# A change to a kernel

A Trainium2 kernel in raw Bass. Each change is traced through the code before it is run; then its result is given, and at the end why.

## The inputs

From the reference program:

~~~python
D_MODEL = 1024
BATCH = 1
SEQ = 1024
DEPTH = 1
DSA_HEADS = D_MODEL // 128
DSA_HEAD_DIM = 64
DSA_LATENT = D_MODEL // 8
IDX_HEADS = 4
IDX_DIM = 32
TOPK_MAX = 256
DIFF_HEADS = D_MODEL // 256
DIFF_QK_DIM = 64
DIFF_V_DIM = 2 * DIFF_QK_DIM
DSA_OUT = DSA_HEADS * DSA_HEAD_DIM
DIFF_OUT = DIFF_HEADS * DIFF_V_DIM
MIX_WIDTH = DSA_OUT + DIFF_OUT
IN_SPLITS = (DSA_HEADS * DSA_HEAD_DIM,
             DSA_LATENT,
             IDX_HEADS * IDX_DIM,
             IDX_DIM,
             IDX_HEADS,
             DIFF_HEADS * 2 * DIFF_QK_DIM,
             DIFF_HEADS * 2 * DIFF_QK_DIM,
             DIFF_HEADS * DIFF_V_DIM)
IN_WIDTH = sum(IN_SPLITS)
Q_BLOCK = 128
N_GROUPS = 4
EXPERTS_PER_GROUP = 8
N_EXPERTS = N_GROUPS * EXPERTS_PER_GROUP
EXPERT_TOPK = 2
D_EXPERT = D_MODEL // 4
EPS = 1e-6
kernel_name = "hybrid_dsa_diffattn_hmoe_block"
_drawn_inputs = setup_inputs
def setup_inputs(seed: int = 0) -> dict:
    key = jax.random.key(seed)
    ks = jax.random.split(key, 26)
    f32 = jnp.float32
    D = D_MODEL
    def nrm(k, shape, std):
        return jax.random.normal(k, shape, f32) * std
    def gain(k, shape):
        return 1.0 + 0.05 * jax.random.normal(k, shape, f32)
    return {
        "x": nrm(ks[0], (BATCH, SEQ, D), 1.0),
        "c": nrm(ks[1], (BATCH, D), 1.0),
        "w_ada": nrm(ks[2], (DEPTH, D, 6 * D), 0.5 * D ** -0.5),
        "b_ada": nrm(ks[3], (DEPTH, 6 * D), 0.02),
        "g_attn": gain(ks[4], (DEPTH, D)),
        "w_in": nrm(ks[5], (DEPTH, D, IN_WIDTH), D ** -0.5),
        "g_kv": gain(ks[6], (DEPTH, DSA_LATENT)),
        "w_uk": nrm(ks[7], (DEPTH, DSA_HEADS, DSA_LATENT, DSA_HEAD_DIM), DSA_LATENT ** -0.5),
        "w_uv": nrm(ks[8], (DEPTH, DSA_HEADS, DSA_LATENT, DSA_HEAD_DIM), DSA_LATENT ** -0.5),
        "lam_q1": nrm(ks[9], (DEPTH, DIFF_QK_DIM), 0.1),
        "lam_k1": nrm(ks[10], (DEPTH, DIFF_QK_DIM), 0.1),
        "lam_q2": nrm(ks[11], (DEPTH, DIFF_QK_DIM), 0.1),
        "lam_k2": nrm(ks[12], (DEPTH, DIFF_QK_DIM), 0.1),
        "g_sub": gain(ks[13], (DEPTH, DIFF_V_DIM)),
        "w_out": nrm(ks[14], (DEPTH, MIX_WIDTH, D), MIX_WIDTH ** -0.5),
        "g_moe": gain(ks[15], (DEPTH, D)),
        "w_group": nrm(ks[16], (DEPTH, D, N_GROUPS), D ** -0.5),
        "b_group": nrm(ks[17], (DEPTH, N_GROUPS), 0.01),
        "w_router": nrm(ks[18], (DEPTH, D, N_EXPERTS), D ** -0.5),
        "b_router": nrm(ks[19], (DEPTH, N_EXPERTS), 0.01),
        "w_gate": nrm(ks[20], (DEPTH, N_EXPERTS, D, D_EXPERT), D ** -0.5),
        "w_up": nrm(ks[21], (DEPTH, N_EXPERTS, D, D_EXPERT), D ** -0.5),
        "w_down": nrm(ks[22], (DEPTH, N_EXPERTS, D_EXPERT, D), D_EXPERT ** -0.5),
        "g_final": gain(ks[23], (D,)),
    }
def setup_inputs(seed=0):
    import zlib
    import numpy as np
    out = dict(_drawn_inputs(seed))
    spreads = {}
    factors = {'g_kv': 7.386,
     'lam_q1': 8.0,
     'lam_k1': 8.0,
     'lam_k2': 43.744,
     'g_sub': 5.134,
     'g_moe': 3.457,
     'b_group': 8.0,
     'b_router': 8.0,
     'lam_q2': 8.0}
    for name, (base, spread) in spreads.items():
        noise = np.random.default_rng([zlib.crc32(name.encode()), seed]).standard_normal(out[name].shape)
        drawn = base * np.exp(spread * noise) if base else spread * noise
        out[name] = __import__('jax').numpy.asarray(drawn.astype(out[name].dtype))
    for name, factor in factors.items():
        out[name] = (out[name] * factor).astype(out[name].dtype)
    return out
~~~

## The kernel

This version passes the check below. Parts that the changes do not touch are left out, as marked.

~~~python
import math
from contextlib import ExitStack
import concourse.bass as bass
from concourse import mybir
F32 = mybir.dt.float32
I32 = mybir.dt.int32
U32 = mybir.dt.uint32
BF16 = mybir.dt.bfloat16
ALU = mybir.AluOpType
ACT = mybir.ActivationFunctionType
AX_X = mybir.AxisListType.X
P = 128
BANK = 512
# ... lines 14 to 37 left out
def hybrid_layer(nc, x, c, w_ada, b_ada, g_attn, w_in, g_kv, w_uk, w_uv, lam_q1, lam_k1, lam_q2, lam_k2,
                 g_sub, w_out, g_moe, w_group, b_group, w_router, b_router, w_gate, w_up, w_down, g_final, out):
    _, S, D = x.shape
    T = S // P
    KC = D // P
    _, NH, LAT, DH = w_uk.shape
# ... lines 44 to 46 left out
    NE = w_router.shape[2]
    EPG = NE // NG
    NR = NG + NE
# ... lines 50 to 56 left out
    NDIFF = DIFF // DV
    TOPK = min(256, S // 4)
    T0 = TOPK // P
    EPS = 1e-6
    LAM0 = 0.8 - 0.6 * math.exp(0.0)
    NEG = -1e30
# ... lines 63 to 69 stand in the diff
    NOV = 30
    SPILLED = 6
    EARLY = 4
    IN_X = 2
    CHUNKS = [a for a in SEQ for _ in range(CAPS[a])]
    NSTEP = len(CHUNKS) // 4
    NT = NSTEP + NOV
# ... lines 77 to 82 left out
    UNITS = 4
# ... lines 84 to 92 left out
    parts, last_use = [], {}
# ... lines 94 to 116 left out
    y_dram = nc.dram_tensor("expert_rows", [2 * S, D], F32, kind="Internal").ap()
    ctx = ExitStack()
    with ctx:
        def sb(name, shape, dt=F32):
            return ctx.enter_context(nc.sbuf_tensor(name, shape, dt))
        def sem(name):
            return ctx.enter_context(nc.semaphore(name))
# ... lines 124 to 136 left out
        HT = sb("HT", [P, KC, S])
        QKV = sb("QKV", [P, 6 * 4096])
        X = sb("X", [P, 8192])
        SC = sb("SC", [P, SCW])
        BIAS = sb("BIAS", [P, 3, S])
        W7 = sb("W7", [P, 4 * S])
        R = sb("R", [P, S])
        ident = sb("ident", [P, P])
        ones = sb("ones", [P, P])
        earlier = sb("earlier", [P, P])
# ... lines 147 to 160 left out
        cact32 = sb("cact32", [P, KC, 32])
# ... lines 162 to 165 left out
        ss = sb("ss", [P, 4 * T])
# ... lines 167 to 171 left out
        wgr = sb("wgr", [P, KC, NR])
# ... lines 173 to 182 left out
        logits = sb("logits", [P, T, NR])
# ... lines 184 to 190 left out
        ovi = sb("ovi", [P, NOV + 2], I32)
        PS = ctx.enter_context(nc.psum_tensor("PS", [P, 8, BANK], F32))
# ... lines 193 to 196 left out
        lst, dst_rows = (SC[:, 4 * S + NT * i:4 * S + NT * (i + 1)].bitcast(I32) for i in range(2))
# ... lines 198 to 205 left out
        XT = X[:, :].rearrange("p (t d) -> p t d", t=T)
# ... lines 207 to 217 left out
        HF = HT[:, :, :].rearrange("p k n -> p (k n)")
# ... lines 219 to 253 left out
        ranked, rank_ps, rank_read, runs = sem("ranked"), sem("rank_ps"), sem("rank_read"), sem("runs")
# ... lines 255 to 258 left out
        lam_ready, lam_exp, op_sb = sem("lam_ready"), sem("lam_exp"), sem("op_sb")
        cols_ps, cols_sb, cexp_done, cact_done = sem("cols_ps"), sem("cols_sb"), sem("cexp_done"), sem("cact_done")
        sq_done, rstd_done, xn_done = sem("sq_done"), sem("rstd_done"), sem("xn_done")
        rstd_lat, rstd_x2, rstd_out = 3, 3, 3 + T
# ... lines 263 to 274 left out
        dchain, sel_done = sem("dchain"), sem("sel_done")
# ... lines 276 to 280 left out
        act_in = sem("act_in")
# ... lines 282 to 287 left out
        oh_done, route_done = sem("oh_done"), sem("route_done")
        gu_in = [sem(f"gu_in{i}") for i in range(GUS)]
        dn_in = [sem(f"dn_in{i}") for i in range(DNS)]
        xg_in = [sem(f"xg_in{i}") for i in range(2)]
        y_out = [sem(f"y_out{i}") for i in range(2)]
# ... lines 293 to 299 stand in the diff
                 QKV[:, 12288:16384], SC[:, 0:4096]]
        dn_at = [QKV[:, 4096:6144], QKV[:, 10240:12288], QKV[:, 18432:20480], QKV[:, 16384:18432], X[:, 4096:6144],
                 X[:, 6144:8192], BIAS[:, 0:2, :].rearrange("p a n -> p (a n)")]
# ... lines 303 to 321 stand in the diff
        pairs = lat_v[:, 256:512]
        ovc = lat_v[:, 256:256 + 5 * NE].rearrange("p (a e) -> p a e", e=NE)
        chosen, tally = (BIAS[:, 0, T * NE * i:T * NE * (i + 1)].rearrange("p (t e) -> p t e", t=T) for i in range(2))
        em, fell, gk = BIAS[:, 0, 512:512 + NE], BIAS[:, 0, 544:544 + NE], BIAS[:, 0, 576:576 + NG]
        past_row, slot_row = BIAS[:, 0, 640:768], BIAS[:, 0, 768:896]
        iota_last, iota_128, iota_1 = gkv[:, :], gsub[:, 0:NOV + 1], gsub[:, 64:64 + NOV]
# ... lines 328 to 330 left out
        low_tok, high_tok = by_slot(R[:, 0:8 * NSTEP], NSTEP), by_slot(R[:, 160:160 + 16 * NSTEP], 2 * NSTEP)
# ... lines 332 to 337 left out
        weight_is = R[:, 160:160 + 24 * NSTEP].bitcast(BF16).rearrange("p (k t a n) -> p k t a n", k=2, t=T, a=3)
# ... lines 339 to 346 left out
        def gate_up_load(sp, e, b, halves=(0, 1)):
# ... lines 348 to 353 left out
        passed, tables_set = sem("passed"), sem("tables_set")
# ... lines 355 to 360 stand in the diff
            eng.sem_inc(passed, 1)
        block = ctx.enter_context(nc.Block())
        @block.sync
        def _(sp):
            sp.dma_start(vrows[0:MODC, :], b_ada[0, 0:2 * D].rearrange("(j p) -> j p", p=P)).then_inc(vec_in, 16)
            for i, v in enumerate((c, g_attn)):
# ... lines 367 to 379 left out
            def b_load(r):
                sp.dma_start(brow[:, r % 2, :], b_ada[:, BANK * (4 + r):BANK * (5 + r)]).then_inc(b_in[r % 2], 16)
# ... lines 382 to 408 left out
            for r in range(NROW):
# ... lines 410 to 413 left out
                sp.dma_start(mod_dram[:, BANK * r:BANK * (r + 1)], mrow[r % 4]).then_inc(row_out[r % 4], 16)
# ... lines 415 to 419 left out
            for i in range(4, HALVES // 2):
# ... lines 421 to 426 stand in the diff
                sp.wait_ge(row_out[i], 4 * NROW)
            for i, src in enumerate((mod_dram[0, D:2 * D], mod_dram[0, 2 * D:3 * D], g_moe[0])):
# ... lines 429 to 431 left out
            sp.dma_start(gate_row, mod_dram[:, 0:D].partition_broadcast(P).rearrange("p o n -> p (o n)")
                         ).then_inc(vec_in, 16)
            sp.wait_ge(pv_done, GROUPS[NA])
            for t in range(T):
                sp.dma_start(XT[:, t, :], x_d[t]).then_inc(x_in[min(t, 1)], 16)
# ... lines 437 to 444 left out
            for t in range(SPILLED):
# ... lines 446 to 449 left out
                elif t == EARLY + 1:
# ... lines 451 to 453 left out
                    sp.wait_ge(op_sb, 2 * EARLY)
# ... lines 455 to 470 left out
            sp.wait_ge(route_done, 1)
# ... lines 472 to 476 left out
            sp.wait_ge(sel_ps, 5)
# ... lines 478 to 483 stand in the diff
                    for w in freed(n, GUS):
                        gate_up_load(sp, expert_of(w), w % GUS)
                if n >= 1:
# ... lines 487 to 492 stand in the diff
                e = sp.value_load(ovi[0:1, bass.ds(j, 1)], min_val=0, max_val=NE - 1)
                gate_up_load(sp, e, b)
                down_load(sp, e, b)
            with sp.If(n_ov > 0):
# ... lines 497 to 500 left out
                with sp.Fori(0, NOV // 2) as i:
                    for b in range(2):
                        with sp.If(n_ov > 2 * i + b):
                            sp.wait_ge(y_sb, 4 * i + 2 * (NSTEP + b + 1))
# ... lines 505 to 518 stand in the diff
            link = Chain(pool, pchain)
            pool.memset(ident[:, :], 0.0).then_inc(pchain, 1)
            pool.memset(earlier[:, :], 1.0).then_inc(pchain, 1)
            link.n = 2
            pool.wait_ge(pchain, 2)
            pool.affine_select(out=ident[:, :], in_=ident[:, :], compare_op=ALU.not_equal, fill=1.0, base=0,
                               pattern=[[-1, P]], channel_multiplier=1).then_inc(consts, 1)
            pool.memset(ones[:, :], 1.0).then_inc(consts, 1)
            pool.affine_select(out=earlier[:, :], in_=earlier[:, :], compare_op=ALU.is_ge, fill=0.0, base=-1,
                               pattern=[[1, P]], channel_multiplier=-1).then_inc(consts, 1)
            pool.memset(neghalf[:, :], -0.5).then_inc(consts, 1)
            pool.memset(part32[:, :], 1.0 / 32).then_inc(consts, 1)
            for odd, step in enumerate((1, -1)):
                pool.iota(iota_p[:, :].rearrange("p (g q o s) -> p q g o s", g=2, q=2, o=8)[:, odd],
                          pattern=[[2 * ROWS, 2], [step, 8], [8, 4]], base=(ROWS + 7) * odd, channel_multiplier=0,
                          allow_small_or_imprecise_dtypes=True).then_inc(consts, 1)
            pool.iota(tok1[:, :], pattern=[[0, 1]], base=1, channel_multiplier=1,
                      allow_small_or_imprecise_dtypes=True).then_inc(consts, 1)
            pool.iota(first_tok[:, :], pattern=[[S, 2], [P, T]], base=0, channel_multiplier=0,
                      allow_small_or_imprecise_dtypes=True).then_inc(consts, 1)
            pool.iota(iota_t[:, :], pattern=[[1, NT]], base=0, channel_multiplier=0,
                      allow_small_or_imprecise_dtypes=True).then_inc(consts, 1)
            pool.iota(tok[:, :], pattern=[[P, T]], base=0, channel_multiplier=1,
                      allow_small_or_imprecise_dtypes=True).then_inc(consts, 1)
            link(pool.iota(R[:, :], pattern=[[1, S]], base=P - S, channel_multiplier=-1,
                           allow_small_or_imprecise_dtypes=True))
            pool.affine_select(out=R[:, :], in_=R[:, :], compare_op=ALU.is_ge, fill=NEG, base=S - P,
                               pattern=[[-1, S]], channel_multiplier=1).then_inc(consts, 1)
            def rstd(col, n, width, scale=1.0):
                link(pool.tensor_scalar(ss[:, col:col + n], ss[:, col:col + n], 1.0 / width, EPS, ALU.mult, ALU.add))
                return pool.tensor_tensor(ss[:, col:col + n], ss[:, col:col + n], neghalf[:, 0:n], ALU.pow)
            for half in range(2):
                pool.wait_ge(sq_done, T // 2 * (half + 1))
                rstd(T // 2 * half, T // 2, D).then_inc(rstd_done, 1)
            pool.wait_ge(w_in_out, 16)
            pool.tensor_copy(WD[:, :, 0:LAT], WI[:, :, 0:LAT]).then_inc(wcopy, 1)
            pool.tensor_copy(WD[:, :, LAT:LAT + IH], WI[:, :, NIDX - IH:NIDX]).then_inc(wcopy, 1)
# ... lines 556 to 561 stand in the diff
                pool.wait_ge(ix_acc, IH * (i + 1))
                diag = SC[:, sc_off[t] + P * t:sc_off[t] + P * (t + 1)]
                pool.affine_select(out=diag, in_=diag, compare_op=ALU.is_ge, fill=LOW, base=0,
                                   pattern=[[-1, P]], channel_multiplier=1).then_inc(ix_mask, 1)
# ... lines 566 to 586 left out
            for t in range(T):
                pool.wait_ge(x2_sq, t + 1)
                rstd(2 * T + t, 1, D).then_inc(rstd_done, 1)
            def gather(n):
                if n >= 2:
                    pool.wait_ge(t_ps, n - 1)
                if n >= HELD:
                    m = n - HELD
                    pool.wait_ge(y_out[m % 2], 16 * (m // 2 + 1))
                pool.indirect_dma_start(out=held[n % HELD], out_offset=None, in_=h2_dram,
                                        in_offset=bass.IndirectOffsetOnAxis(ap=lst[:, n:n + 1].bitcast(U32), axis=0),
                                        bounds_check=S - 1, oob_is_err=False).then_inc(xg_in[n % 2], 16)
            def scatter(n):
# ... lines 600 to 606 stand in the diff
                pool.tensor_copy(idx[:, b:b + 1], lst[:, bass.ds(n, 1)]).then_inc(idx_done, 1)
                pool.tensor_copy(idx[:, b + 2:b + 3], dst_rows[:, bass.ds(n, 1)]).then_inc(idx_done, 1)
# ... lines 609 to 612 left out
                pool.indirect_dma_start(out=held[ob], out_offset=None, in_=h2_dram,
                                        in_offset=bass.IndirectOffsetOnAxis(ap=idx[:, b:b + 1].bitcast(U32), axis=0),
                                        bounds_check=S - 1, oob_is_err=False).then_inc(xg_in[ob], 16)
                pool.wait_ge(y_sb, 4 * i + 2 * (NSTEP + b + 1))
                settle(pool)
# ... lines 618 to 630 stand in the diff
                scatter(n)
            n_ov = pool.value_load(ovi[0:1, NOV:NOV + 1], min_val=0, max_val=NOV)
# ... lines 633 to 650 stand in the diff
        def _(act):
            act.wait_ge(cols_sb, 1)
            act.activation(cexp[:, :], cols[:, MODC:MODC + KC], ACT.Exp, scale=-1.0).then_inc(cexp_done, 1)
            for t in range(T):
# ... lines 655 to 657 left out
                act.activation(BIAS[:, 2, :], XT[:, t, :], ACT.Square, accum_out=ss[:, t:t + 1]).then_inc(sq_done, 1)
            for g in range(2 * KC):
                half, j = g // KC, g % KC
                if g not in xt_on_dve:
                    act.wait_ge(xt_ps, g + 1)
                    act.activation(HT[:, j, BANK * half:BANK * (half + 1)], PS[:, g % 4, :], ACT.Copy).then_inc(xt_act, 1)
# ... lines 664 to 669 left out
            act.dma_start(wuk[:, :, :], w_uk[0].rearrange("h c d -> c h d")).then_inc(act_in, 16)
            act.dma_start(wuv[:, :, :], w_uv[0].rearrange("h c d -> c h d")).then_inc(act_in, 16)
# ... lines 672 to 692 left out
            def keep_projected(p):
# ... lines 694 to 699 left out
                if slab < UNITS:
                    scale = qscale[:, slab:slab + 1]
                else:
                    scale = DH ** -0.5 * 2.0 ** (8 * (slab - UNITS + 1) // NDIFF) if slab < 2 * UNITS else 1.0
# ... lines 704 to 825 left out
            def ev_t(e, b):
# ... lines 827 to 829 left out
                for c_ in range(KC // 2):
                    at = slice(P * c_, P * (c_ + 1))
                    end = act.activation(hgT[b][:, at], PS[:, 0, at], ACT.Identity, bias=modc[:, 0, c_:c_ + 1],
                                         scale=gm[:, c_:c_ + 1])
# ... lines 834 to 853 left out
            act.wait_ge(route_done, 2)
            n_ov = act.value_load(ovi[0:1, NOV:NOV + 1], min_val=0, max_val=NOV)
            with act.If(n_ov > 0):
                with act.Fori(0, NOV // 2) as i:
                    for b in range(2):
                        with act.If(n_ov > 2 * i + b):
                            n = 2 * i + (NSTEP + b)
                            ev_t(n, over(b))
# ... lines 862 to 878 stand in the diff
            link = Chain(dve, dchain)
# ... lines 880 to 886 left out
            dve.tensor_copy(cact32[:, :, :], cact[:, :].unsqueeze(2).to_broadcast([P, KC, 32])).then_inc(cact_done, 1)
            dve.wait_ge(consts, 12)
            link(dve.tensor_reduce(fold[:, 0:ID], ident[:, :].rearrange("p (g n) -> p n g", g=4), AX_X, ALU.add))
            dve.tensor_copy(fold[:, ID:P].rearrange("p (g n) -> p g n", g=3),
                            fold[:, 0:ID].unsqueeze(1).to_broadcast([P, 3, ID])).then_inc(fold_done, 1)
            for u in range(UNITS):
                for m in range(2):
                    dve.memset(qscale[DH * m:DH * (m + 1), u:u + 1], DH ** -0.5 * 2.0 ** (8 * (2 * u + m + 1) // NH)
                               ).then_inc(dchain, 1)
            link.n += 2 * UNITS
            link(dve.tensor_scalar(cols[:, KC:2 * KC], cols[:, KC:2 * KC], 1.0, None, ALU.add))
            for t in range(T):
                dve.wait_ge(rstd_done, t // (T // 2) + 1)
                dve.tensor_scalar(XT[:, t, :], XT[:, t, :], ss[:, t:t + 1], None, ALU.mult).then_inc(xn_done, 1)
            def ada_sums(b, count):
# ... lines 902 to 906 left out
                dve.sem_inc(count, 1)
# ... lines 908 to 1169 left out
            def one_hots(chain, q0, n, tiles, slots, cols, got, rows, ready):
                reach, counted, row = cols
# ... lines 1172 to 1227 left out
            for t in range(T + 1):
                if t < T:
                    for h in range(2):
# ... lines 1231 to 1241 left out
                        if n < 2 * EARLY:
                            dve.tensor_tensor(proj[:, h, :], PS[:, n % 4, :], gate_row[:, part], ALU.mult
                                              ).then_inc(op_sb, 1)
                        else:
                            dve.wait_ge(out_row_in, 16)
                            by_block = lambda a: a.rearrange("p (k n) -> p k n", n=P)
                            dve.tensor_tensor(by_block(proj[:, h, :]), by_block(PS[:, n % 4, :]),
                                              gate_late[:, KC // 2 * h:KC // 2 * (h + 1), :], ALU.mult).then_inc(op_sb, 1)
                        dve.wait_ge(op_sb, n + 1)
# ... lines 1251 to 1254 left out
                        ins = dve.tensor_tensor(XT[:, t, part], proj[:, h, :], XT[:, t, part], ALU.add)
# ... lines 1256 to 1258 left out
                        dve.wait_ge(wgr_ready, 2)
                    route(t - 1)
# ... lines 1261 to 1283 stand in the diff
                link(dve.reciprocal(pg, pg))
                link(dve.tensor_scalar(w1, e2, 1.0, None, ALU.add))
# ... lines 1286 to 1288 left out
                root = ss[:, 2 * T:2 * T + T]
# ... lines 1290 to 1298 left out
            def spread_weights(low, tiles, out_):
                for a in range(3):
                    end = dve.scalar_tensor_tensor(out=out_[:, :, :, a, :], in0=low, scalar=0.0,
                                                   in1=weight_part[a].unsqueeze(3).to_broadcast([P, 2, T, tiles]),
                                                   op0=ALU.is_gt, op1=ALU.mult)
                    end.then_inc(weights_at, 1)
# ... lines 1305 to 1307 left out
            def place_overflow():
# ... lines 1309 to 1325 left out
                dve.tensor_scalar(lst[:, NSTEP:NT], PS[:, 3, 0:NOV], -1.0, None, ALU.add).then_inc(ov_list, 1)
                dve.tensor_scalar(dst_rows[:, NSTEP:NT], PS[:, 3, NOV:2 * NOV], -1.0, None, ALU.add).then_inc(ov_chain, 1)
# ... lines 1328 to 1333 left out
                dve.sem_inc(ov_list, 1)
# ... lines 1335 to 1339 left out
            def ev_y(e, buf, weight, is_first, counted):
                for h in range(2):
# ... lines 1342 to 1346 left out
                    dve.scalar_tensor_tensor(out=held[buf][:, part], in0=held[buf][:, part], scalar=is_first,
                                             in1=PS[:, 5 + h, :], op0=ALU.mult, op1=ALU.add).then_inc(y_sb, 1)
            def ev_t(e, b):
# ... lines 1350 to 1354 left out
                    end = dve.tensor_scalar(hgT[b][:, P * c_:P * (c_ + 1)], PS[:, 1, at], gm[:, c_:c_ + 1],
                                            modc[:, 0, c_:c_ + 1], ALU.mult, ALU.add)
# ... lines 1357 to 1369 stand in the diff
                if n + 2 < NSTEP:
                    ev_t(n + 2, n % 2)
# ... lines 1372 to 1382 stand in the diff
                        with dve.If(n_ov > 2 * i + b):
                            ev_t(2 * i + (NSTEP + b), over(b))
                            ev_hid(2 * i + (NSTEP + b), over(b), 6 * i + 3 * (NSTEP + b))
# ... lines 1386 to 1415 stand in the diff
            pe.wait_ge(consts, 12)
            pe.wait_ge(vec_in, 16 * 3)
            nv = MODC + 2 * KC
            pe.transpose(PS[:, 6, 0:nv], vrows, ident[0:nv, 0:nv]).then_inc(cols_ps, 1)
            def turn_x(half, js):
                pe.wait_ge(xn_done, 4 * half + 4)
                for j in js:
                    g = KC * half + j
                    if g >= 4 and g - 4 in xt_on_dve:
                        pe.wait_ge(xt_dve, xt_on_dve.index(g - 4) + 1)
# ... lines 1426 to 1678 left out
            def choose(q):
# ... lines 1680 to 1686 left out
                pe.matmul(at, earlier[:, :], chosen[:, q, :], start=(q == 0), stop=True).then_inc(rank_ps, 1)
# ... lines 1688 to 1697 left out
            def send_places():
                pe.wait_ge(op_sb, 2 * EARLY + 2)
                pe.wait_ge(ranked, 2)
                pe.matmul(PS[:, 1, 0:NE], tok[0:NE, 0:1].to_broadcast([NE, P]), place[:, 4 + NE:4 + 2 * NE], start=True,
                          stop=True).then_inc(sel_ps, 1)
                for i in range(2):
                    pe.wait_ge(ranked, 3 + i)
                    end = pe.matmul(PS[:, 0, NE * i:NE * (i + 1)], place[:, 2 + i:3 + i].to_broadcast([NE, P]),
                                     ident[0:NE, 0:NE], start=True, stop=True)
# ... lines 1707 to 1713 stand in the diff
                if t == 0:
                    pe.wait_ge(cols_sb, 2)
                    pe.wait_ge(wgr_in, 32)
                    for j in range(KC):
                        end = pe.matmul(PS[:, 7, 0:NR], mcol[:, j:j + 1].to_broadcast([P, P]), wgr[:, j, :],
                                         start=(j == 0), stop=(j == KC - 1))
                    end.then_inc(cols_ps, 1)
                if 1 <= t <= T:
                    q = t - 1
                    pe.wait_ge(x2_half, 2 * q + 2)
                    for h in range(2):
                        if q:
                            pe.wait_ge(h2T_sb, 2 * (q - 1) + h + 1)
                        for i in range(4):
# ... lines 1728 to 1733 stand in the diff
                    if t == EARLY + 1:
                        pe.wait_ge(runs, EARLY)
# ... lines 1736 to 1742 left out
                if 1 <= t <= T:
# ... lines 1744 to 1748 left out
                    for j in range(KC):
                        end = pe.matmul(PS[:, 6, 0:NR], h2T[:, q % 2, P * j:P * (j + 1)],
                                         wgr[:, j, :], start=(j == 0), stop=(j == KC - 1))
                    end.then_inc(lg_ps, 1)
                if t >= T:
                    choose(t - 2)
                if t == T:
# ... lines 1756 to 1762 stand in the diff
            keep_warm(6)
            pe.wait_ge(oh_done, 12)
            list_tokens(2, EARLY + 2, T, NSTEP, row_is, low_tok, high_tok, first=False).then_inc(sel_ps, 1)
            keep_warm(14)
            pe.wait_ge(route_done, 1)
# ... lines 1768 to 1775 left out
            def gate_up(e, b, parts, arrived):
                pe.wait_ge(t_sb, 2 * e + 2)
                for w, count in arrived:
                    pe.wait_ge(gu_in[w], 2 * count)
# ... lines 1780 to 1820 left out
            list_weights(6, 0, NSTEP, row_is, weight_is).then_inc(sel_ps, 1)
# ... lines 1822 to 1830 left out
            pe.wait_ge(route_done, 2)
            n_ov = pe.value_load(ovi[0:1, NOV:NOV + 1], min_val=0, max_val=NOV)
            with pe.If(n_ov > 0):
# ... lines 1834 to 1836 left out
                list_weights(3, 2 * NOV, NOV, ov_row_is, ov_weight_is).then_inc(sel_ps, 1)
                with pe.Fori(0, NOV // 2) as i:
                    for b in range(2):
                        with pe.If(n_ov > 2 * i + b):
# ... lines 1841 to 1843 left out
                            gate_up(n, over(b), [(b, 0, 4)], [(b, came(GUS))])
                            turn_hidden(n, over(b))
                            down_proj(n, over(b), [(b, 0, 4)], [(b, came(DNS))])
            def add_into(i, stationary, rows, start, stop):
                for h in range(2):
# ... lines 1849 to 1858 stand in the diff
    import numpy as _np
    import concourse.bacc as _bacc
# ... lines 1861 to 1873 left out
~~~

## The check

Each version is built for the chip and then run in the instruction-level simulator with its race detector on. The run must end, and the outputs must be finite and agree with the reference within bounds. A version can fail by a data race, a semaphore race, a deadlock, NaN or inf, wrong values, a read of memory that it has not written, or a refusal by the build. The simulator fills memory that was never written with NaN and refuses most reads of bytes that still belong to an earlier tile.

## Change 1, to the kernel above

~~~diff
--- before.py
+++ after.py
@@ -63,7 +63,7 @@
     LOW = -3.0e38
     FIXED = 0
     CAPS = [10, 5, 4, 4, 4, 4] + [3] * 7 + [2] * 9 + [1] * 10
-    SEQ = [25, 26, 5, 23, 3, 12, 31, 14, 29, 20, 0, 7, 9, 16, 17, 6, 27, 4, 28, 19, 21, 8, 13, 11, 18, 30, 1, 10, 2, 24, 22, 15]
+    SEQ = [10, 22, 30, 15, 24, 7, 0, 31, 18, 27, 9, 21, 29, 16, 12, 20, 19, 6, 14, 11, 5, 28, 17, 23, 3, 1, 8, 2, 25, 26, 13, 4]
     ROWS = 32
     GUS = 7
     DNS = 7
@@ -293,7 +293,8 @@
         idx_done, t_ps, t_sb, gu_ps, sg_done, hid_done, ht_ps, ht_sb, dn_ps, y_sb, rows_out = (
             sem(n) for n in ("idx_done", "t_ps", "t_sb", "gu_ps", "sg_done", "hid_done", "ht_ps",
                              "ht_sb", "dn_ps", "y_sb", "rows_out"))
-        yg_in = [sem(f"yg_in{i}") for i in range(T)]
+        yg_in = [sem(f"yg_in{i}") for i in range(4)]
+        yg_ahead, yg_again, marked, y_last = sem("yg_ahead"), sem("yg_again"), sem("marked"), sem("y_last")
         cb_done, fin_sq, fin_done, fin_out, mix_ps = (
             sem(n) for n in ("cb_done", "fin_sq", "fin_done", "fin_out", "mix_ps"))
         gu_at = [QKV[:, 0:4096], QKV[:, 6144:10240], QKV[:, 20480:24576], W7[:, :], X[:, 0:4096],
@@ -303,19 +304,36 @@
         WGU = [w.rearrange("p (g c n) -> p c g n", g=2, c=KC) for w in gu_at]
         WDN = [w.rearrange("p (c n) -> p c n", c=2) for w in dn_at]
         HELD = 5
-        held = [HF[:, a:a + 1024] for a in (0, 1024, 7168, 4096, 5120)]
+        held = [HF[:, a:a + 1024] for a in (7168, 0, 1024, 4096, 5120)]
         hgT = [HF[:, 2048 + 1024 * i:3072 + 1024 * i] for i in range(2)]
         sg = [HF[:, 6144 + 256 * i:6400 + 256 * i] for i in range(2)]
         hh_done, x2_half = sem("hh_done"), sem("x2_half")
         hidT = [HF[:, 6656 + 256 * i:6912 + 256 * i] for i in range(2)]
-        gfin = BIAS[:, 2, :]
-        mixed = (0, 2, 4, 6)
+        gfin = HF[:, 3072:3072 + D]
+        AHEAD, NLATE = 4, 3
+        LATE = NSTEP - NLATE
+        read = (4, 5, 6, 7)
+        last = (0, 1, 4, 5, 2, 6, 3, 7)
+        summed = (0, 1, 4, 5, 2, 6, 3, 7)
+        squared = HF[:, 6144:6144 + D]
+        wgr_room = wgr[:, :, :].rearrange("p k n -> p (k n)")
+        cact_room = cact32[:, :, :].rearrange("p k n -> p (k n)")
+        mark_room = [BIAS[:, 2, P * i:P * (i + 1)] for i in range(1, 8)] + [wgr_room[:, P * i:P * (i + 1)] for i in range(2)]
+        mark_room += [cact_room[:, 0:P], earlier[:, :], BIAS[:, 2, 0:P]]
+        marks = [mark_room[NLATE * i:NLATE * (i + 1)] for i in range(AHEAD)]
+        zero_rows = W7[:, D:2 * D]
+        iota_tok = BIAS[:, 2, 0:P]
+        late_tok = logits[:, :, :].rearrange("p t n -> p (t n)")[:, 2 * NT + 5 * T + NLATE:2 * NT + 5 * T + NLATE * (1 + AHEAD)].rearrange(
+            "p (i j) -> p i j", j=NLATE)
+        late_dst = logits[:, :, :].rearrange("p t n -> p (t n)")[:, 2 * NT + 5 * T:2 * NT + 5 * T + NLATE]
         logit_room = logits[:, :, :].rearrange("p t n -> p (t n)")
         row_weight, row_first = logit_room[:, 0:NT], logit_room[:, NT:2 * NT]
         weight_part = [logit_room[:, 2 * NT + T * a:2 * NT + T * (a + 1)].bitcast(BF16).rearrange("p (k t) -> p k t", k=2)
                        for a in range(3)]
         weight_rest = logit_room[:, 2 * NT + 3 * T:2 * NT + 5 * T].rearrange("p (k t) -> p k t", k=2)
-        yg = [[QKV[:, D * (2 * i + k):D * (2 * i + k + 1)] for k in range(2)] for i in range(T)]
+        assert max(last_use[25], last_use[26]) < LATE and GUS == 7 and DNS == 7
+        yg_home = [X[:, 2048 * i:2048 * (i + 1)] for i in range(4)] + [QKV[:, 2048 * i:2048 * (i + 1)] for i in range(4)]
+        yg = [[a[:, D * k:D * (k + 1)] for k in range(2)] for a in yg_home]
         pick = wuk[:, :, :].rearrange("p h d -> p (h d)").rearrange("p (k t e) -> p k t e", k=2, t=T)
         lat_v = wuv[:, :, :].rearrange("p h d -> p (h d)")
         rank_sb = lat_v[:, 0:T * NE].rearrange("p (t e) -> p t e", t=T)
@@ -355,6 +373,8 @@
         weights_at = sem("weights_at")
         def over(b):
             return (NSTEP + b) % 2
+        def scattered(b):
+            return len(range(b, LATE, 2))
         def uses(b):
             return len(range(b, NSTEP, 2))
         def settle(eng):
@@ -421,6 +441,11 @@
                 slab_load(i)
             sp.dma_start(wgr[:, :, 0:NG], w_group[0].rearrange("(j p) n -> p j n", p=P)).then_inc(wgr_in, 16)
             sp.dma_start(wgr[:, :, NG:NR], w_router[0].rearrange("(j p) n -> p j n", p=P)).then_inc(wgr_in, 16)
+            sp.wait_ge(tables_set, 2 * NE + 1)
+            for t in range(AHEAD):
+                for k in range(2):
+                    row = S * k + P * t
+                    sp.dma_start(y_dram[row:row + P, :], zero_rows).then_inc(yg_ahead, 16)
             sp.wait_ge(qk_done, NA)
             sp.dma_start(wo, w_out[0].rearrange("(k p) n -> p k n", p=P)).then_inc(w_in_out, 16)
             for i in range(4):
@@ -478,6 +503,10 @@
             sp.dma_start(out_row, mod_dram[:, 3 * D:4 * D].partition_broadcast(P).rearrange("p o n -> p (o n)")
                          ).then_inc(out_row_in, 16)
             down_load(sp, expert_of(6), 6)
+            def expert_rows(t, landed):
+                for k in range(2):
+                    row = S * k + P * t
+                    sp.dma_start(yg[t][k], y_dram[row:row + P, :]).then_inc(landed, 16)
             for n in range(NSTEP + 1):
                 if n < NSTEP:
                     sp.wait_ge(gu_ps, n + 1)
@@ -487,6 +516,11 @@
                     sp.wait_ge(dn_ps, 2 * n)
                     for w in freed(n - 1, DNS):
                         down_load(sp, expert_of(w), w % DNS)
+                    if n == LATE:
+                        for b in range(2):
+                            sp.wait_ge(y_out[b], 16 * scattered(b))
+                        for t in range(AHEAD):
+                            expert_rows(t, yg_in[t])
             sp.wait_ge(route_done, 2)
             n_ov = sp.value_load(ovi[0:1, NOV:NOV + 1], min_val=0, max_val=NOV)
             def overflow_load(j, b):
@@ -505,14 +539,16 @@
                             settle(sp)
                             with sp.If(n_ov > 2 * i + (b + 2)):
                                 overflow_load(2 * i + (b + 2), b)
+                sp.wait_ge(rows_out, 1)
+                sp.wait_ge(marked, NLATE * AHEAD + AHEAD)
+                for t in range(AHEAD):
+                    expert_rows(t, yg_again)
             sp.wait_ge(rows_out, 1)
-            for t in range(T):
-                for k in range(2):
-                    row = S * k + P * t
-                    sp.dma_start(yg[t][k], y_dram[row:row + P, :]).then_inc(yg_in[t], 16)
-            for t in range(T):
-                sp.wait_ge(fin_done, t + 1)
-                sp.dma_start(out[0, P * t:P * (t + 1), :], XT[:, t, :]).then_inc(fin_out, 16)
+            for i, t in enumerate(read):
+                expert_rows(t, yg_in[i])
+            for i, t in enumerate(last):
+                sp.wait_ge(fin_done, i + 1)
+                sp.dma_start(out[0, P * t:P * (t + 1), :], yg[t][0]).then_inc(fin_out, 16)
             sp.wait_ge(fin_out, 16 * T)
         @block.gpsimd
         def _(pool):
@@ -556,6 +592,7 @@
             for a in range(NE):
                 pool.memset(tables[:, 0, a:a + 1], float(ROWS * CAPS[a])).then_inc(tables_set, 1)
                 pool.memset(tables[:, 1, a:a + 1], float(ROWS * CHUNKS.index(a))).then_inc(tables_set, 1)
+            pool.memset(zero_rows, 0.0).then_inc(tables_set, 1)
             pool.wait_ge(lat_sq, T)
             rstd(T, T, LAT).then_inc(rstd_done, 1)
             for i, t in enumerate(sel_tiles):
@@ -600,7 +637,8 @@
                 pool.wait_ge(y_sb, 2 * n + 2)
                 pool.indirect_dma_start(out=y_dram, out_offset=bass.IndirectOffsetOnAxis(
                                             ap=dst_rows[:, n:n + 1].bitcast(U32), axis=0), in_=held[n % HELD], in_offset=None,
-                                        bounds_check=2 * S - 1, oob_is_err=False).then_inc(y_out[n % 2], 16)
+                                        bounds_check=2 * S - 1, oob_is_err=False
+                                        ).then_inc(y_out[n % 2] if n < LATE else y_last, 16)
             def overflow_rows(n, i, b):
                 ob = over(b)
                 pool.wait_ge(t_ps, n - 1)
@@ -618,13 +656,16 @@
                 pool.indirect_dma_start(out=y_dram, out_offset=bass.IndirectOffsetOnAxis(
                                             ap=idx[:, b + 2:b + 3].bitcast(U32), axis=0), in_=held[ob], in_offset=None,
                                         bounds_check=2 * S - 1, oob_is_err=False).then_inc(y_out[ob], 16)
-                pool.wait_ge(y_out[ob], i * 16 + 16 * (uses(ob) + 1))
+                pool.wait_ge(y_out[ob], i * 16 + 16 * (scattered(ob) + 1))
             pool.wait_ge(route_done, 1)
             for i in range(2):
                 pool.wait_ge(h2_out[i], 16 * (T // 2))
             for n in range(4):
                 gather(n)
+            pool.iota(iota_tok, pattern=[[1, P]], base=1, channel_multiplier=0,
+                      allow_small_or_imprecise_dtypes=True).then_inc(tables_set, 1)
             pool.wait_ge(route_done, 2)
+            pool.wait_ge(yg_ahead, 32 * AHEAD)
             for n in range(NSTEP):
                 if n + 4 < NSTEP:
                     gather(n + 4)
@@ -633,18 +674,20 @@
             with pool.If(n_ov > 0):
                 pool.wait_ge(ov_list, 2)
                 for b in range(2):
-                    pool.wait_ge(y_out[b], 16 * uses(b))
+                    pool.wait_ge(y_out[b], 16 * scattered(b))
+                pool.wait_ge(y_last, 16 * NLATE)
                 with pool.Fori(0, NOV // 2) as i:
                     for b in range(2):
                         with pool.If(n_ov > 2 * i + b):
                             overflow_rows(2 * i + (NSTEP + b), i, b)
                             settle(pool)
             for b in range(2):
-                pool.wait_ge(y_out[b], 16 * uses(b))
+                pool.wait_ge(y_out[b], 16 * scattered(b))
+            pool.wait_ge(y_last, 16 * NLATE)
             pool.sem_inc(rows_out, 1)
-            for t in range(T):
+            for i, t in enumerate(last):
                 mean = ss[:, 3 * T + t:3 * T + t + 1]
-                pool.wait_ge(fin_sq, t + 1)
+                pool.wait_ge(fin_sq, i + 1)
                 link(pool.tensor_tensor(mean, mean, eps_row[:, t:t + 1], ALU.add))
                 pool.tensor_tensor(mean, mean, neghalf[:, 0:1], ALU.pow).then_inc(rstd_done, 1)
         @block.scalar
@@ -862,17 +905,12 @@
                             ev_sg(n, over(b))
                             ev_h(n, over(b))
             act.dma_start(gfin, g_final.partition_broadcast(P)).then_inc(act_in, 16)
-            for t in range(T):
-                if t in mixed:
-                    i = mixed.index(t)
-                    act.wait_ge(mix_ps, i + 1)
-                    whole = PS[:, 2 * i:2 * i + 2, :].rearrange("p a n -> p (a n)")
-                else:
-                    act.wait_ge(cb_done, t // 2 + 1)
-                    whole = XT[:, t, :]
-                if t:
-                    act.wait_ge(fin_sq, t)
-                act.activation(HF[:, 0:D], whole, ACT.Square, scale=D ** -0.5,
+            for n, t in enumerate(last):
+                act.wait_ge(cb_done, summed.index(t) + 1)
+                whole = yg[t][0]
+                if n:
+                    act.wait_ge(fin_sq, n)
+                act.activation(squared, whole, ACT.Square, scale=D ** -0.5,
                                accum_out=ss[:, 3 * T + t:3 * T + t + 1]).then_inc(fin_sq, 1)
         @block.vector
         def _(dve):
@@ -1261,23 +1299,9 @@
             place_tokens(EARLY + 2, 2)
             dve.wait_ge(sel_ps, 4)
             dve.tensor_scalar(lst[:, 0:NSTEP], PS[:, 2, 0:NSTEP], -1.0, None, ALU.add).then_inc(route_done, 1)
-            dve.tensor_scalar(dst_rows[:, 0:NSTEP], PS[:, 2, NSTEP:2 * NSTEP], -1.0, None, ALU.add).then_inc(dchain, 1)
-            link.n += 1
             dve.tensor_tensor(gx[:, :, :], logits[:, :, 0:NG], vg.unsqueeze(2).to_broadcast([P, T, NG]), ALU.subtract
                               ).then_inc(e2_in, 1)
             dve.tensor_tensor(e2, v2, v1, ALU.subtract).then_inc(e2_in, 1)
-            dve.wait_ge(rank_ps, T + 1)
-            dve.memset(zeros, 0.0).then_inc(dchain, 1)
-            link.n += 1
-            link(dve.tensor_copy(rank_sb, rank))
-            link(dve.scalar_tensor_tensor(out=ni, in0=count, scalar=float(P - 1), in1=cap, op0=ALU.add,
-                                          op1=ALU.subtract))
-            link(dve.tensor_scalar(ni, ni, 7, None, ALU.arith_shift_right))
-            link(dve.tensor_scalar(n_over, ni, 0.0, None, ALU.max))
-            link(dve.tensor_tensor_scan(ov_end, zeros, n_over, 0.0, ALU.add, ALU.add))
-            link(dve.tensor_tensor(ov_base, ov_end, n_over, ALU.subtract))
-            link(dve.tensor_copy(ovi[:, NOV:NOV + 1], ov_end[:, NE - 1:NE]))
-            dve.sem_inc(route_done, 1)
             def weigh_experts():
                 dve.wait_ge(route_exp, 2)
                 link(dve.tensor_reduce(pg, gx[:, :, :], AX_X, ALU.add))
@@ -1357,13 +1381,36 @@
                 end.then_inc(t_sb, 1)
             dve.wait_ge(modc_set, 1)
             weigh_experts()
+            spread_weights(low_tok, NSTEP, weight_is)
             link(dve.tensor_scalar(row_first[:, 0:NSTEP], PS[:, 2, NSTEP:2 * NSTEP], float(S) + 0.5, None, ALU.is_lt))
-            spread_weights(low_tok, NSTEP, weight_is)
+            dve.tensor_scalar(dst_rows[:, 0:LATE], PS[:, 2, NSTEP:NSTEP + LATE], -1.0, None, ALU.add).then_inc(dchain, 1)
+            link.n += 1
+            link(dve.tensor_scalar(late_dst, PS[:, 2, LATE:NSTEP], P * AHEAD + 0.5, None, ALU.is_ge))
+            link(dve.tensor_tensor(late_dst, late_dst, PS[:, 2, NSTEP + LATE:2 * NSTEP], ALU.mult))
+            link(dve.tensor_scalar(dst_rows[:, LATE:NSTEP], late_dst, -1.0, None, ALU.add))
+            link(dve.tensor_copy(late_tok[:, 0, :], PS[:, 2, LATE:NSTEP]))
+            for i in range(1, AHEAD):
+                link(dve.tensor_scalar(late_tok[:, i, :], PS[:, 2, LATE:NSTEP], float(-P * i), None, ALU.add))
             ev_t(0, 0)
+            dve.wait_ge(rank_ps, T + 1)
+            dve.memset(zeros, 0.0).then_inc(dchain, 1)
+            link.n += 1
+            link(dve.tensor_copy(rank_sb, rank))
+            link(dve.scalar_tensor_tensor(out=ni, in0=count, scalar=float(P - 1), in1=cap, op0=ALU.add,
+                                          op1=ALU.subtract))
+            link(dve.tensor_scalar(ni, ni, 7, None, ALU.arith_shift_right))
+            link(dve.tensor_scalar(n_over, ni, 0.0, None, ALU.max))
+            link(dve.tensor_tensor_scan(ov_end, zeros, n_over, 0.0, ALU.add, ALU.add))
+            link(dve.tensor_tensor(ov_base, ov_end, n_over, ALU.subtract))
+            link(dve.tensor_copy(ovi[:, NOV:NOV + 1], ov_end[:, NE - 1:NE]))
+            dve.sem_inc(route_done, 1)
             dve.wait_ge(sel_ps, 5)
             link(keep_weights(0, PS[:, 6, 0:3 * NSTEP], NSTEP))
             ev_hid(0, 0, 0)
             ev_t(1, 1)
+            def add_pair(t):
+                dve.wait_ge(yg_in[t], 32)
+                dve.tensor_tensor(yg[t][0], yg[t][0], yg[t][1], ALU.add).then_inc(marked, 1)
             for n in range(NSTEP):
                 if n + 1 < NSTEP:
                     ev_hid(n + 1, (n + 1) % 2, 3 * n + 1)
@@ -1372,11 +1419,21 @@
                 if n == 0:
                     dve.wait_ge(out_row_in, 32)
                 ev_y(n, n % HELD, row_weight[:, n:n + 1], row_first[:, n:n + 1], 3 * n + (2 if n + 1 < NSTEP else 1))
+                if n == 3:
+                    dve.wait_ge(tables_set, 2 * NE + 2)
+                if 3 <= n < 3 + NLATE * AHEAD:
+                    i, j = divmod(n - 3, NLATE)
+                    dve.tensor_scalar(marks[i][j], iota_tok, late_tok[:, i, j:j + 1], None, ALU.is_equal).then_inc(marked, 1)
+                if n == NSTEP - 2:
+                    add_pair(0)
+            for t in range(1, AHEAD):
+                add_pair(t)
             dve.wait_ge(route_done, 2)
             n_ov = dve.value_load(ovi[0:1, NOV:NOV + 1], min_val=0, max_val=NOV)
             with dve.If(n_ov > 0):
                 for b in range(2):
-                    dve.wait_ge(y_out[b], 16 * uses(b))
+                    dve.wait_ge(y_out[b], 16 * scattered(b))
+                dve.wait_ge(y_last, 16 * NLATE)
                 place_overflow()
                 with dve.Fori(0, NOV // 2) as i:
                     for b in range(2):
@@ -1386,30 +1443,40 @@
                             dve.wait_ge(idx_done, 8 * i + 4 * (b + 1))
                             ev_y(2 * i + (NSTEP + b), over(b), ov_scale[:, b:b + 1], ov_scale[:, b + 2:b + 3],
                                  6 * i + 3 * (NSTEP + b) + 1)
-            dve.wait_ge(act_in, 48)
+                dve.wait_ge(yg_again, 32 * AHEAD)
+                for t in range(AHEAD):
+                    dve.tensor_tensor(yg[t][0], yg[t][0], yg[t][1], ALU.add).then_inc(yg_again, 1)
+                dve.wait_ge(yg_again, 33 * AHEAD)
+            dve.sem_inc(marked, 1)
+            def mix(t):
+                dve.wait_ge(mix_ps, t + 1)
+                dve.wait_ge(marked, NLATE * AHEAD + t + 1)
+                dve.tensor_tensor(yg[t][0], yg[t][0], PS[:, 2 * t:2 * t + 2, :].rearrange("p a n -> p (a n)"),
+                                  ALU.add).then_inc(cb_done, 1)
             def combine(t):
                 y1, y2 = yg[t]
-                dve.wait_ge(yg_in[t], 32)
-                dve.tensor_tensor(XT[:, t, :], y1, y2, ALU.add).then_inc(cb_done, 1)
+                dve.wait_ge(yg_in[read.index(t)], 64)
+                dve.tensor_tensor(y1, y1, y2, ALU.add).then_inc(cb_done, 1)
             def finish(t):
-                whole = XT[:, t, :]
-                if t in mixed:
-                    i = mixed.index(t)
-                    whole = PS[:, 2 * i:2 * i + 2, :].rearrange("p a n -> p (a n)")
-                dve.wait_ge(rstd_done, rstd_out + t + 1)
-                dve.scalar_tensor_tensor(out=XT[:, t, :], in0=whole, scalar=ss[:, 3 * T + t:3 * T + t + 1], in1=gfin,
+                dve.wait_ge(rstd_done, rstd_out + last.index(t) + 1)
+                dve.scalar_tensor_tensor(out=yg[t][0], in0=yg[t][0], scalar=ss[:, 3 * T + t:3 * T + t + 1], in1=gfin,
                                          op0=ALU.mult, op1=ALU.mult).then_inc(fin_done, 1)
-            combine(1)
+            mix(0)
+            dve.wait_ge(act_in, 48)
             finish(0)
-            combine(3)
+            mix(1)
+            combine(4)
             finish(1)
+            combine(5)
+            finish(4)
+            mix(2)
+            finish(5)
+            combine(6)
+            mix(3)
             finish(2)
-            combine(5)
-            finish(3)
-            finish(4)
-            finish(5)
             combine(7)
             finish(6)
+            finish(3)
             finish(7)
         @block.tensor
         def _(pe):
@@ -1707,7 +1774,8 @@
                 end.then_inc(sel_ps, 1)
             def keep_warm(n):
                 for _ in range(n):
-                    pe.matmul(PS[:, 3, 0:2 * P], ident[:, :], HT[:, KC - 1, BANK:BANK + 2 * P], start=True, stop=True)
+                    pe.matmul(PS[:, 3, 0:2 * P].rearrange("p (a n) -> p a n", a=2), ident[:, :],
+                              ident[:, :].unsqueeze(1).to_broadcast([P, 2, P]), start=True, stop=True)
             for t in range(T + 2):
                 if t < T:
                     project_out(2 * t)
@@ -1728,6 +1796,9 @@
                             end = pe.transpose(PS[:, 4 + h, P * i:P * (i + 1)],
                                                 XT[:, q, P * (4 * h + i):P * (4 * h + i + 1)], ident[:, :])
                         end.then_inc(h2T_ps, 1)
+                    if t == T:
+                        pe.wait_ge(op_sb, 2 * T)
+                        keep_warm(2)
                 if 2 <= t < T:
                     if t != EARLY + 2:
                         choose(t - 2)
@@ -1756,7 +1827,7 @@
                     pe.wait_ge(op_sb, 2 * T)
                     pe.wait_ge(oh_done, 8)
                     list_tokens(2, 0, EARLY + 2, NSTEP, row_is, low_tok, high_tok, last=False)
-                    keep_warm(5)
+                    keep_warm(8)
             pe.wait_ge(runs, T)
             pe.wait_ge(rank_read, 3)
             pe.matmul(PS[:, 7, T * NE:(T + 1) * NE], ones[:, :], tally[:, T - 1, :], start=True, stop=True).then_inc(rank_ps, 1)
@@ -1849,10 +1920,14 @@
                     end = pe.matmul(PS[:, 2 * i + h, :], stationary, rows[:, BANK * h:BANK * (h + 1)], start=start,
                                      stop=stop)
                 return end
-            for i, t in enumerate(mixed):
-                pe.wait_ge(yg_in[t], 32)
-                add_into(i, ident[:, :], yg[t][0], True, False)
-                add_into(i, ident[:, :], yg[t][1], False, True).then_inc(mix_ps, 1)
+            for i in range(AHEAD):
+                if i == 2:
+                    pe.wait_ge(marked, NLATE * AHEAD + AHEAD + 1)
+                for j in range(NLATE):
+                    pe.wait_ge(marked, NLATE * i + j + 1)
+                    pe.wait_ge(y_sb, 2 * (LATE + j + 1))
+                    end = add_into(i, marks[i][j], held[(LATE + j) % HELD], j == 0, j == NLATE - 1)
+                end.then_inc(mix_ps, 1)
 _INS = ["x", "c", "w_ada", "b_ada", "g_attn", "w_in", "g_kv", "w_uk", "w_uv", "lam_q1", "lam_k1", "lam_q2", "lam_k2",
         "g_sub", "w_out", "g_moe", "w_group", "b_group", "w_router", "b_router", "w_gate", "w_up", "w_down", "g_final"]
 def kernel(**inputs):
~~~

### Trace

1. Hunks in order.
 - `SEQ` is permuted.
 - `yg_in` shrinks to four semaphores; `yg_ahead`, `yg_again`, `marked`, `y_last` are added.
 - `held` is reordered; `gfin` moves to HF 3072; marks go to BIAS row 2, `wgr`, `cact32`, `earlier`; `late_tok`/`late_dst` go in `logits`; `yg` moves to X and QKV.
 - `scattered(b)` is added.
 - SP zeroes y_dram rows of tiles 0–3 from `zero_rows` (W7), and reads those tiles early at n == LATE.
 - SP re-reads after overflow, and reads tiles 4–7 last.
 - Pool adds a memset and an iota; late scatters count on `y_last`.
 - ACT squares `yg`.
 - DVE moves the overflow count, delays `dst_rows`, and builds marks, `add_pair` and `mix`.
 - PE changes `keep_warm` and adds mark matmuls into PS banks 0–7.

2. Sizes. CAPS sums to 10+5+16+21+18+10 = 80, so NSTEP = 20, LATE = 17, NT = 50. `logits` has 8*36 = 288 columns. `late_dst` takes 140:143 and `late_tok` 143:155, past `weight_rest`, which ends at 140. `mark_room` has 7+2+1+1+1 = 12 = 3*4 places; `wgr` has 288 columns for 256, and `cact32` has exactly 256 for 128 used.

3. Does `SEQ` keep every expert, and does the assert hold? All of 0..31 occur once. Cumulative caps end position 24 at chunk 60, position 25 at 65 and position 26 at 68. Their last steps are 14, 16 and 16. Both 25 and 26 are below 17, if `last_use` is keyed by position, as `expert_of(w), w % GUS` suggests. The lines that fill it are left out.

4. May X be overwritten at n = 17? SP has passed `wait_ge(dn_ps, 2 * n)` = 34, so steps 0..16 are through down projection. X holds gate/up slot 4 and down slots 4 and 5; their last positions are 25 and 26, both finished. The wait `16 * scattered(b)` is 9*16 and 8*16, every early scatter. Step 16's scatter needs no further SP load: position 31 needed position 24, free after step 14. There is no cycle.

5. Are late rows counted once? `late_dst` tests `PS[:, 2, LATE:NSTEP]`, the token plus one, not the destination, against 512.5. A token below 512 gets destination -1 for either choice, and the bounds check drops it. A token of 512 or more keeps its row. `late_tok[:, i]` is token+1-128i against an iota of 1..128, so the tile-i mark hits only its tile. An empty slot holds 0 and matches nothing. Its held row is stale but finite, on what is printed, so a zero mark adds zero. Late scatters thus name rows of tiles 4–7 only, disjoint from the early reads. Unwritten rows of tiles 0–3 read as zeros, because Pool waits `yg_ahead` 128 before its first scatter.

6. `dst_rows` is now written after `weigh_experts`. Does scatter 0 see it? Scatter waits `y_sb`, incremented by `ev_y`, which follows the linked chain on DVE. The bank 2 reads precede `ev_t(0, 0)`, and `gate_up` waits `t_sb`; so those reads are closed.

7. The rank read of bank 7 now follows `ev_t(0, 0)`. The banks of `gate_up` and `turn_hidden` are in left-out lines, so whether PE may reach bank 7 at step 0 cannot be settled. DVE finishes this read before `ev_t(1, 1)`, so step 1 onward cannot touch it early.

8. Held buffers: steps 17, 18, 19 use held 2, 3, 4. Overflow uses `held[ob]` with ob 0 or 1. The mark matmuls therefore still find their rows. `squared` covers `sg` and `hidT`, both finished. `gfin` lies in `hgT[1]`; ACT issues the DMA after its last `ev_sg`, which follows gate/up 19 reading it.

9. Mark timing: n = 3..14 gives `marked` 1..12. The last mark is written in place over `iota_tok`, element for element. `add_pair(0)` at n = 18 makes 13, the others 16, and `sem_inc` 17. PE fills banks 0–3 after `y_sb` 36, 38, 40; their earlier readers were passed by `t_sb` and the hidden stage. For i == 2 it waits 17, after all `ev_y`, so banks 5 and 6 are free of DVE reads.

10. Tail order. DVE issues sums as 0,1,4,5,2,6,3,7, equal to `summed`; finishes are 0,1,4,5,2,6,3,7, equal to `last`. ACT, Pool and SP count by the same order. `mix(2)` needs `mix_ps` 3, which does not wait on a finish.

11. Semaphore reuse: can `yg_in[1] >= 32` be met by the second batch? The second batch follows `rows_out`, hence `y_sb` 40. Sem 0 is closed, because `add_pair(0)` precedes `ev_y(19)`. For sems 1..3 no wait puts the first landing before the second issue. Both batches go out from SP in order, of identical 128-partition shape, so each engine sees all four in sequence. The Trainium skill's DMA page says the increment is a strongly ordered write that lands only after that engine's earlier writes, yet also warns that two DMAs sharing one semaphore can mix counts. The second batch starts only after late scatters finish, long after the first. This remains a risk in principle.

12. W7: SP reads `zero_rows` for eight DMAs, and later `gate_up_load` writes slot 3, all W7, with only Pool ever waiting `yg_ahead`. Both are SP DMAs. The Trainium skill's DMA page says a later descriptor's completion on one queue of an engine means earlier ones finished reading, but not that it starts writing after that, and nothing orders separate engines. The interval contains all of attention. Whether W7 1024:2048 holds anything else then is in left-out lines.

13. `keep_warm`: the moving operand is `ident` broadcast, 256 columns; the output is bank 3. The added two follow `op_sb` 16, after bank 3's last projection is read. It no longer reads HT 7680, which is now `held[0]`. Operands are legal.

14. Overflow: SP waits `marked` 16 before re-reading; DVE waits `yg_again` 128, adds 4, then waits 132. Counts agree, and `rows_out` comes from Pool without needing SP's re-read.

15. Weighing: values, counts and orders close. The open points are the `yg_in` reuse and the W7 read before its reload, both between DMAs of one SP queue, and bank 7 in unseen lines. The riskiest new access is the early read of y_dram under late scatters, closed by the token test in `late_dst`. The forecast is a pass, with a race as the main alternative.

Verdict before the run: it passes the check (chance of passing: 60 in 100).

### Result

The version failed with a semaphore race.

~~~text
SemaphoreRace: SP (I-1417) increments semaphore 238:yg_in1 from 32 to 48 and is not ordered after DVE (I-6438)'s wait for it >= 32, which can be met by SP (I-1255) (incremented it to 16), SP (I-1256) (incremented it to 32) and also by SP (I-1256) (incremented it to 32) and this update: on hardware the wait may pass after either.
~~~

## Trying a fix

Step 11 left this open for semaphores 1 to 3: `yg_in1` rises from 32 to 48 by SP's second batch (I-1417), unordered with DVE's wait for 32 (I-6438), which the early pair (I-1255, I-1256) should meet. SP must first learn that `add_pair(1)` to `add_pair(3)` passed; `marked` 16 says so.

~~~diff
--- before.py
+++ after.py
@@ -545,4 +545,5 @@
                     expert_rows(t, yg_again)
             sp.wait_ge(rows_out, 1)
+            sp.wait_ge(marked, NLATE * AHEAD + AHEAD)
             for i, t in enumerate(read):
                 expert_rows(t, yg_in[i])
@@ -1429,4 +1430,5 @@
             for t in range(1, AHEAD):
                 add_pair(t)
+            dve.wait_ge(marked, NLATE * AHEAD + AHEAD)
             dve.wait_ge(route_done, 2)
             n_ov = dve.value_load(ovi[0:1, NOV:NOV + 1], min_val=0, max_val=NOV)
~~~

`marked` reaches 16 only after 12 marks and four `add_pair` sums, each behind its `yg_in` wait, so SP's second batch is ordered after all four waits. The DVE wait keeps the bare `sem_inc` to 17 from standing in for a sum in flight, for SP and for `mix`. Neither wait needs the second batch, so no cycle arises, and no semaphore is added. A fault later in the tail, or a wrong value, may still be hidden. Chance of passing: 77 in 100.

The patched version passed the check.

The run confirms that the two waits together pass the check; the patched version was not run on a chip. The patch cures the fault. SP's wait supplies the missing order; DVE's wait was not tested alone. Given up is a possible overlap of the second reads with the first sums. Waiting `NLATE * AHEAD + i + 1` before each tile would keep more of it.

## Why change 1 failed

The message names the fault, and the Trainium skill's DMA page gives the reason: engines finish independently, so two transfers in flight that share a semaphore can fill each other's count. Before the change `yg_in` had `T` semaphores, one per tile, each used for one pair of reads. After it, semaphores 0 to 3 each carry two pairs, and for 1 to 3 nothing holds back the second pair until the first has landed or the wait on it has passed. A chip could therefore sum rows not yet landed; this was not run.

The trace in hindsight. Step 11 reached the fault and then discounted it. It wrote that for sems 1..3 "no wait puts the first landing before the second issue", then leaned on SP issue order, equal shapes and "long after the first".

Equal ring order on each engine does not help. One engine may have given four increments while another has given none, and the sum can still reach 32. Elapsed time is not an ordering either. The printed order shows it: `for t in range(1, AHEAD): add_pair(t)` stands after the `NSTEP` loop, while without overflow SP's second batch waits only `rows_out`, which then needs nothing from those sums.

Step 14 counted `marked` 16 inside SP's overflow branch but did not note that the path without overflow lacks it. Step 15 then ranked a certain missing order below a pass. Step 9 counted the last sum as 16 and the bare `sem_inc` as 17 in that order, though a bare increment need not wait for a sum in flight; the patch's DVE wait supplies that order.

The other suspicion, W7 zero rows against the later reload (step 12), stands in lines the repair leaves unchanged. The patched version has them too, and the check did not object. Step 12 left one point open: within one queue of one engine, a later packet's write does come after an earlier packet's read. Nothing orders different engines, and whether a wait closes that part rests on left-out lines.

To carry over. When a change lets a second batch of DMAs reuse a semaphore, look for an order, direct or through other engines, that puts the second issue after every wait on the first batch, or after the increments which those waits count. Queue order and elapsed time do not supply it.
